# A change to a kernel

A Trainium2 kernel in raw Bass. Each change is traced through the code before it is run; then its result is given, and at the end why.

## The inputs

From the reference program:

~~~python
D_MODEL = 1024
BATCH = 1
SEQ = 512
DEPTH = 1
EPS = 1e-6
NEG_INF = -1e30
FORCE_SCORE = 1e4
N_BRANCH = 3
GMLP_WIDTH = 1024
GMLP_GROUPS = 4
GMLP_GROUP_DIM = GMLP_WIDTH // GMLP_GROUPS
GMLP_CHUNK = 128
NSA_HEADS = 16
NSA_KV_GROUPS = 4
NSA_HEAD_DIM = 64
NSA_HPG = NSA_HEADS // NSA_KV_GROUPS
NSA_Q_WIDTH = NSA_HEADS * NSA_HEAD_DIM
NSA_KV_WIDTH = NSA_KV_GROUPS * NSA_HEAD_DIM
CMP_BLOCK = 32
CMP_STRIDE = 16
CMP_HIDDEN = 256
SEL_BLOCK = 64
SEL_TOP_N = 16
WINDOW = 512
NSA_Q_CHUNK = 64
RNN_WIDTH = 1024
RNN_HEADS = 16
RNN_HEAD_DIM = RNN_WIDTH // RNN_HEADS
CONV_WIDTH = 4
LRU_C = 8.0
D_FF = -(-8 * D_MODEL // (3 * 256)) * 256
IN_SPLITS = (GMLP_WIDTH, GMLP_WIDTH, NSA_Q_WIDTH, 6 * NSA_KV_WIDTH, N_BRANCH * NSA_HEADS, RNN_WIDTH, RNN_WIDTH, N_BRANCH * D_MODEL)
D_IN = sum(IN_SPLITS)
DEPTH_2 = 2
ATT_PATTERNS = ((128, 1), (512, 4), (2048, 16))
N_ATT_GROUPS = 3
ATT_HEADS_PER_GROUP = 4
ATT_HEAD_DIM = 128
ATT_OUT = ATT_HEADS_PER_GROUP * ATT_HEAD_DIM
def setup_inputs(seed=0):
    out = dict(first_inputs(seed))
    for name, value in second_inputs(seed + 1).items():
        if name != "x":
            out[name + "_2"] = value
    return out
def setup_inputs(seed=0):
    import zlib
    import numpy as np
    out = dict(_drawn_inputs(seed))
    spreads = {}
    factors = {'gmlp_ln_g': 2.895,
     'gmlp_ln_b': 3.111,
     'nsa_pe_k': 8.0,
     'rnn_ba': 6.623,
     'rnn_bx': 4.555,
     'norm_w_2': 8.0,
     'b_ada_2': 8.0,
     'ret_gn_w_2': 8.0,
     'final_norm_w_2': 5.71}
    for name, (base, spread) in spreads.items():
        noise = np.random.default_rng([zlib.crc32(name.encode()), seed]).standard_normal(out[name].shape)
        drawn = base * np.exp(spread * noise) if base else spread * noise
        out[name] = __import__('jax').numpy.asarray(drawn.astype(out[name].dtype))
    for name, factor in factors.items():
        out[name] = (out[name] * factor).astype(out[name].dtype)
    return out
~~~

## The kernel

This version passes the check below. Parts that the changes do not touch are left out, as marked.

~~~python
from contextlib import ExitStack
from typing import NamedTuple
import numpy as np
import concourse.bass as bass
from concourse import mybir
ALU = mybir.AluOpType
ACT = mybir.ActivationFunctionType
F32 = mybir.dt.float32
F32R = mybir.dt.float32r
BF16 = mybir.dt.bfloat16
I32 = mybir.dt.int32
AX = mybir.AxisListType.X
P = 128
SEQ = 512
TB = SEQ // P
DM = 1024
KT = DM // P
W = 512
EPS = 1e-6
NEG = -1e30
GROUPS, HPG, DH = 4, 4, 64
CMP_L, CMP_S = 32, 16
NCMP = (SEQ - CMP_L) // CMP_S + 1
# ... lines 24 to 28 left out
LAYERS = 2
AH = 4
NG = 3
RES = 4
RH, RD = 4, 256
IN2 = dict(qa=0, ka=1536, va=3072, za=4608, ret=5120, ga=9216, gr=10240)
V_CONV, V_CONVB, V_BA, V_BX, V_LAM, V_C, V_PEK, V_PEV, V_END = 0, 32, 40, 48, 56, 64, 72, 88, 104
B_ID, B_CAUSAL, B_D1, B_D2, B_CMP = 0, 128, 256, 1152, 1408
B_END = B_CMP + TB * NCMP
C_ID, C_TRIL, C_ANY, C_TH, C_END = 0, 128, 256, 257, 258
# ... lines 39 to 41 left out
TURN.append(2.0 * np.pi - sum(TURN))
PI_IN = 3.1415925
# ... lines 44 to 50 stand in the diff
    u1: int = 0
    h: int = 0
# ... lines 53 to 56 left out
def C(**kw):
    return Counts(**kw)
MERGE = [("gate", C(g=1, u0=1, s=4)), ("proj", C(g=1, u1=1))]
STEPS = [
# ... lines 61 to 84 left out
    ("layer", LAYERS, [
        ("ada", C(g=6, u0=1, u1=1, h=1, l=1)),
        ("norm", C(u0=1, u1=1, h=8, l=8)),
        ("za", C(g=1, u0=1)),
        ("head", AH, [("q", C(g=1, u1=1)), ("k", C(g=1, u0=1)), ("v", C(g=1, u1=1)),
# ... lines 90 to 96 stand in the diff
]
MERGED = {"merge_b": 0, "merge_a": 8, "merge_c": 16, "merge_att": 24, "merge_ret": 32}
# ... lines 99 to 102 left out
VARS = {"norm1": 0, "gmlp": 1, "post1": 2, "norm2": 3, "post2": 4, "layer": 5, "final": 5 + LAYERS * (1 + RH)}
def lay_out(steps, start, prefix, table):
    at = start
# ... lines 106 to 120 left out
def at(name, *turns):
    c, strides = TABLE[name]
    for per, turn in zip(strides, turns, strict=True):
        c = c.plus(per, turn)
    return c
class Chain:
    def __init__(self, eng, sem, turn=0, per=0):
        self.eng, self.sem, self.base, self.per, self.n = eng, sem, turn * per, per, 0
# ... lines 129 to 133 left out
    def link(self, ins):
        self.put(ins)
        self.sync()
    def end(self):
        assert not self.per or self.per == self.n, f"{self.sem}: {self.n} steps, not {self.per}"
def build(nc, a):
    ctx = ExitStack()
    with ctx:
        def sb(name, shape, dt=F32):
            return ctx.enter_context(nc.sbuf_tensor(name, shape, dt))
        def sem(name):
            return ctx.enter_context(nc.semaphore(name))
        raw = sb("raw", [P, 2, 4, W])
        w_split = sb("w_split", [P, 2, 2, 4, W], F32R)
        h_act = sb("h_act", [P, 2, KT, SEQ], F32R)
        y_act = sb("y_act", [P, 2, KT, SEQ], F32R)
        stage = sb("stage", [P, 4, SEQ])
        xres = sb("xres", [P, TB, DM])
        R0 = sb("R0", [P, 4096])
        R2 = sb("R2", [P, 4096])
        merged = sb("merged", [P, KT, SEQ])
        R5 = sb("R5", [P, 2304])
# ... lines 156 to 158 left out
        cb = sb("cb", [P, B_END], BF16)
        cf = sb("cf", [P, C_END])
        small = sb("small", [P, 96])
        PS = ctx.enter_context(nc.psum_tensor("PS", [P, 8, W], F32))
        ident = cf[:, C_ID:C_ID + P]
        ident_b = cb[:, B_ID:B_ID + P]
# ... lines 165 to 167 left out
        qT = R2[:, 0:2048].rearrange("p (h t) -> p h t", h=HPG)
        kT = R2[:, 2048:3072].rearrange("p (b t) -> p b t", b=2)
        Vt = R2[:, 3072:4096].rearrange("p (t n) -> p t n", t=TB)
# ... lines 171 to 178 stand in the diff
        vc = R5[:, 536:664].rearrange("p (g n) -> p g n", g=2)
        Pc = R5[:, 664:664 + 32 * NCMP].rearrange("p (a n) -> p a n", n=NCMP)
        gS = R5[:, 1660:1756].rearrange("p (t n) -> p t n", t=TB)
# ... lines 182 to 192 left out
        row0 = R0[:, :].rearrange("p (t n) -> p t n", t=TB)
        gain_bc = R2[:, 3072:4096]
# ... lines 195 to 202 stand in the diff
        rq = R0[:, 0:2048].rearrange("p (a t) -> p a t", a=4)
        Am = R0[:, 2048:4096].rearrange("p (a t) -> p a t", a=4)
        vv = R2[:, 0:1024].rearrange("p (t n) -> p t n", t=TB)
        zt = R2[:, 1024:2048].rearrange("p (t n) -> p t n", t=TB)
        yr = R2[:, 2048:3072].rearrange("p (t n) -> p t n", t=TB)
        dec = R2[:, 3072:3584]
        gn_bc = R2[:, 3584:3840]
        ss, rstd = small[:, 0:4], small[:, 4:8]
        st6 = small[:, 8:56]
# ... lines 212 to 220 stand in the diff
        (w_hi, w_lo, first_half_done, bank_done, staged, stage_used, hi_made, act_lo, params_in, x_in,
         w1_in, vecs_ps, vecs_ready, x_ready, xn_ready, ss_ready, tr_done, gain_in, merged_ready) = [
            sem(n) for n in """w_hi w_lo first_half_done bank_done staged stage_used hi_made act_lo
            params_in x_in w1_in vecs_ps vecs_ready x_ready xn_ready ss_ready tr_done gain_in
            merged_ready""".split()]
        (pos_in, ang_ready, cs_ready, lam_exp, lam_ready, cond_ready) = [
            sem(n) for n in "pos_in ang_ready cs_ready lam_exp lam_ready cond_ready".split()]
# ... lines 228 to 240 left out
        (aq_ready, ak_ready, av_ready, za_ready, a_s, a_mx, a_exp, a_fac, a_p, a_t, a_pta, a_ptd,
         a_o) = [sem(n) for n in """aq_ready ak_ready av_ready za_ready a_s a_mx a_exp a_fac a_p a_t
            a_pta a_ptd a_o""".split()]
        (ret_in, rprod, rot_ready, vz_ready, rs_ps, am_ready, ro_ps, yr_dve, yr_mul, yr_ready, rtr_ps,
         out_done) = [sem(n) for n in """ret_in rprod rot_ready vz_ready rs_ps am_ready ro_ps
            yr_dve yr_mul yr_ready rtr_ps out_done""".split()]
        (own_start, own_norm, own_nsa, own_gm, own_conv, own_scan, own_y, own_merge, own_ffn, own_ffn2,
         own_post, own_layer, own_lmerge, own_att, own_ret, own_wout, own_final, own_merge_l2, own_merge_c) = [
            sem(n) for n in """dve_start dve_norm dve_nsa dve_gmlp dve_conv dve_scan dve_y dve_merge
# ... lines 250 to 255 stand in the diff
        @block.sync
        def _(sp):
            weights = a["weights"]
            for half in range(2):
                sp.dma_start(raw[:, half, :, :].rearrange("p t n -> p (t n)"),
                             weights[0, half]).then_inc(raw_in[half], 16)
            with sp.Fori(1, TOTAL.g) as g:
                for half in range(2):
                    sp.wait_ge(w_lo, 2 * g + half - 1)
# ... lines 265 to 275 left out
        def _(pool):
# ... lines 277 to 294 left out
            with pool.Fori(0, 2) as gp:
                pool.wait_ge(kc2_ready, gp + 1)
                for kvn, v0 in enumerate((V_PEK, V_PEV)):
                    for lp in range(CMP_L // 2):
# ... lines 299 to 311 stand in the diff
            pool.dma_start(ws, a["gmlp_ws"].rearrange("g t s -> t g s")).then_inc(gm_in, 16)
# ... lines 313 to 317 left out
            pool.wait_ge(act_lo, at("merge_b.gate", 0).l)
            pool.memset(R5[:, 0:2048], 0.0).then_inc(bd_zero, 1)
# ... lines 320 to 339 left out
            with pool.Fori(0, LAYERS) as l:
# ... lines 341 to 345 left out
                with pool.Fori(0, AH) as h:
# ... lines 347 to 353 stand in the diff
                    pool.wait_ge(y_ready, AH * l + AH)
                    pool.dma_start(dec, a["decay"][bass.ds(h, 1), :, :].rearrange("a p n -> (a p) n")
# ... lines 356 to 376 left out
        def _(act):
# ... lines 378 to 382 left out
            def release(s, sem_, value):
                act.wait_ge(sem_, value)
                act.sem_inc(set_free[s], 1)
# ... lines 386 to 390 left out
            def deviation(k):
                act.wait_ge(var_ready, k + 1)
                act.activation(rstd, rstd, ACT.Sqrt).then_inc(dev_ready, 1)
# ... lines 394 to 399 left out
            def skip(c):
                split_hi(c.g + 1, 0)
                split_hi(c.g + 1, 1)
# ... lines 403 to 439 left out
            with act.Fori(0, 2) as gp:
# ... lines 441 to 471 left out
                act.activation(R5[:, 0:248], PS[:, 4, 0:248], ACT.Gelu_apprx_tanh).then_inc(h1_ready, 1)
                act.wait_ge(kcvc_ps, gp + 1)
                act.activation(kcT[0:64, :], PS[0:64, 5, 0:NCMP], ACT.Copy)
                act.activation(kcT[64:128, :], PS[0:64, 5, NCMP:2 * NCMP], ACT.Copy)
# ... lines 476 to 509 stand in the diff
                split_hi(c.g + n + 1, 0)
                for tb in range(TB):
                    act.wait_ge(bank_done, 4 * (c.g + n) + tb + 1)
# ... lines 513 to 588 left out
            with act.Fori(0, LAYERS) as l:
# ... lines 590 to 605 left out
                with act.Fori(0, AH) as h:
                    it = AH * l + h
                    for name, S, to, done, scale in (("q", 1, qa, aq_ready, 128 ** -0.5),
# ... lines 609 to 611 left out
                        for g in range(NG):
                            act.wait_ge(bank_done, 4 * c.g + g + 1)
                            act.activation(to[:, g, :].rearrange("p (r i) -> p r i", r=RES),
                                           PS[:, 4 * S + g, :].rearrange("p (i r) -> p r i", r=RES),
# ... lines 616 to 621 stand in the diff
                        act.wait_ge(bank_done, 4 * c.g + r + 1)
# ... lines 623 to 659 stand in the diff
                merged_hi(c, 24 + 16 * l + 16)
                skip(c)
# ... lines 662 to 665 left out
        def _(dve):
            def split_lo(g, half):
                dve.wait_ge(w_hi, 2 * g + half + 1)
                dve.tensor_tensor(w_split[:, 1, half, :, :], raw[:, half, :, :],
                                  w_split[:, 0, half, :, :].bitcast(F32), ALU.subtract).then_inc(w_lo, 1)
            def skip(c):
                split_lo(c.g + 1, 0)
                split_lo(c.g + 1, 1)
            def low(dst, src, high):
                dve.tensor_tensor(dst, src, high.bitcast(F32), ALU.subtract).then_inc(act_lo, 1)
            def release(s, sem_, value):
                dve.wait_ge(sem_, value)
                dve.sem_inc(set_free[s], 1)
# ... lines 679 to 783 left out
            with dve.Fori(0, 2) as gp:
# ... lines 785 to 794 left out
                own.link(dve.reduce_max(cm[:, 0, :].rearrange("p (b a) -> p b a", b=2), scores, AX))
# ... lines 796 to 809 stand in the diff
                dve.wait_ge(v_ready, 2 * gp + 2)
# ... lines 811 to 813 left out
                own.link(dve.tensor_scalar(fac_c[:, :, 0, :], fac_c[:, :, 0, :], cf[:, C_ANY:C_ANY + 1], None,
# ... lines 815 to 844 stand in the diff
            own = Chain(dve, own_gm)
# ... lines 846 to 971 left out
            with dve.Fori(0, LAYERS) as l:
# ... lines 973 to 991 left out
                dve.sem_inc(set_free[1], 1)
# ... lines 993 to 996 left out
                skip(at("layer.za", l))
# ... lines 998 to 1027 stand in the diff
                        ya.rearrange("p (i r) -> p i r", r=RES),
                        PS[:, 6, :].rearrange("p (r i) -> p i r", r=RES),
# ... lines 1030 to 1035 left out
                with dve.Fori(0, RH) as h:
# ... lines 1037 to 1042 left out
                    for b in range(2):
                        dve.wait_ge(bank_done, 4 * c.g + 2 * b + 2)
                        if b:
                            dve.wait_ge(rot_ready, 4 * it + 2)
                        for k, (bank, tab) in enumerate(((0, cos), (1, sin), (1, cos), (0, sin))):
                            dve.tensor_tensor(Am[:, k, :], PS[:, 2 * b + bank, :], tab, ALU.mult
# ... lines 1049 to 1055 stand in the diff
                        n = SEQ - j * P
                        dve.tensor_tensor(Am[:, j, 0:n], PS[:, j, 0:n], dec[:, 0:n], ALU.mult
# ... lines 1058 to 1068 left out
                    invert(own, VARS["layer"] + (1 + RH) * l + 1 + h)
                    for tb in range(TB):
# ... lines 1071 to 1082 stand in the diff
                own = Chain(dve, own_wout, l, 8)
                merged_lo(c)
                for n in range(2):
                    split_lo(c.g + n + 1, 0)
                    for tb in range(TB):
                        dve.wait_ge(bank_done, 4 * (c.g + n) + tb + 1)
# ... lines 1089 to 1101 left out
        def _(pe):
            def mm(out, lhsT, rhs, start, stop):
                return pe.matmul(out, lhsT, rhs, start=start, stop=stop, skip_group_check=True)
            def group(c, S, tile, feat=True, n=4, width=W, kph=(4, 4), wait=True, bank0=0):
                if wait:
                    pe.wait_ge(set_free[S], (c.u0, c.u1)[S])
                total = sum(kph)
                passes = ((0, 0), (0, 1), (1, 0)) if feat else ((0, 0), (1, 0), (0, 1))
                for half in range(2):
                    pe.wait_ge(w_lo, 2 * c.g + half + 1)
                    ks = range(kph[half])
                    order = [(k, j) for k in ks for j in range(n)] if half == 0 else \
                        [(k, j) for j in range(n) for k in ks]
                    for k, j in order:
                        kt = half * kph[0] + k
                        for x, (wp, ap) in enumerate(passes):
                            first, final = kt == 0 and x == 0, kt == total - 1 and x == 2
                            out = PS[:, 4 * S + bank0 + j, 0:width]
                            if feat:
                                last = mm(out, tile.w(w_split[:, wp, half, k, :], j), tile.a(ap, kt, j), first, final)
                            else:
                                last = mm(out, tile.a(ap, kt, j), w_split[:, wp, half, k, 0:width], first, final)
                        if half == 1 and k == kph[1] - 1:
# ... lines 1125 to 1130 stand in the diff
                def a(self, part, kt, j):
                    return self.buf[:, part, kt, :]
# ... lines 1133 to 1137 left out
                def a(self, part, kt, j):
                    return self.pick(self.buf[:, part, kt, :], j)
# ... lines 1140 to 1163 left out
            with pe.Fori(0, 2) as gp:
# ... lines 1165 to 1188 left out
                for g in range(2):
                    mm(PS[:, 6 + g, 0:16 * NCMP], ident_b,
                       cmask.unsqueeze(2).to_broadcast([P, TB, HPG, NCMP]), True, False)
                    for qb in range(TB):
                        for hp in range(HPG):
                            lo = (HPG * qb + hp) * NCMP
                            last = mm(PS[:, 6 + g, lo:lo + NCMP],
# ... lines 1196 to 1224 stand in the diff
                    if u == 0:
                        pe.wait_ge(pc_ready, gp + 1)
                    else:
                        pe.wait_ge(pct_ready, 8 * gp + u)
# ... lines 1229 to 1260 stand in the diff
                group(c.plus(C(g=n)), n, Hr, feat=False)
            pe.wait_ge(gm_masked, 1)
            pe.wait_ge(set_free[0], at("gmlp_w").u0)
            for g in range(4):
                last = pe.transpose(PS[:, 0, g * P:(g + 1) * P], ws[:, g, :], ident)
            last.then_inc(gw_ps, 1)
# ... lines 1267 to 1318 left out
            with pe.Fori(0, LAYERS) as l:
                c = at("layer.ada", l)
                pe.wait_ge(act_lo, c.l + 1)
                for n in range(6):
                    group(c.plus(C(g=n)), n // 4, cond, feat=False, n=1, wait=n % 4 == 0, bank0=n % 4)
                c = at("layer.norm", l)
                norm_transposes(c, 3 * TB + TB * l)
                pe.wait_ge(act_lo, c.l + KT)
                group(at("layer.za", l), 0, H)
                with pe.Fori(0, AH) as h:
# ... lines 1329 to 1338 stand in the diff
                        b0 = 2 * (r % 2)
                        d1 = B_D1 + (RES - 1 - r) * P
                        mm(PS[:, b0, :], qa[:, 0, r * P:(r + 1) * P], ka[:, 0, :], True, False)
                        mm(PS[:, b0, :], ident_b, cb[:, d1:d1 + W], False, True)
                        mm(PS[:, b0 + 1, 0:256], ident_b, cb[:, B_D2:B_D2 + 256], True, False)
                        for g in (1, 2):
                            last = mm(PS[:, b0 + 1, (g - 1) * P:g * P], qa[:, g, r * P:(r + 1) * P],
                                      ka[:, g, r * P:(r + 1) * P], False, True)
                        last.then_inc(a_s, 1)
                    def transposes(r):
                        pe.wait_ge(a_p, RES * it + r + 1)
                        if r:
                            pe.wait_ge(a_pta, RES * it + r)
# ... lines 1352 to 1358 stand in the diff
                        pe.wait_ge(a_ptd, RES * it + r + 1)
                        for kb in range(6):
                            v = va[:, 0, kb, :] if kb < 4 else va[:, kb - 3, r, :]
                            last = mm(PS[:, 6, r * P:(r + 1) * P], v, PTa[r % 2][:, kb * P:(kb + 1) * P],
                                      kb == 0, kb == 5)
# ... lines 1364 to 1372 stand in the diff
                    values(RES - 1)
                merge("layer.merge_att", l, kph=(2, 2))
# ... lines 1375 to 1381 stand in the diff
                        for x in range(2):
# ... lines 1383 to 1389 stand in the diff
                        for j in range(tb + 1):
# ... lines 1391 to 1401 stand in the diff
                pe.wait_ge(act_lo, c.l + 4)
# ... lines 1403 to 1408 left out
        for half, k in enumerate((4, kts - 4) if kts > 4 else (2, 2)):
# ... lines 1410 to 1416 left out
    for gp in range(2):
# ... lines 1418 to 1519 left out
~~~

## The check

Each version is built for the chip and then run in the instruction-level simulator with its race detector on. The run must end, and the outputs must be finite and agree with the reference within bounds. A version can fail by a data race, a semaphore race, a deadlock, NaN or inf, wrong values, a read of memory that it has not written, or a refusal by the build. The simulator fills memory that was never written with NaN and refuses most reads of bytes that still belong to an earlier tile.

## Change 1, to the kernel above

~~~diff
--- before.py
+++ after.py
@@ -44,7 +44,10 @@
 VEC_ROWS = (("rnn_conv_w", V_CONV, 32), ("rnn_conv_b", V_CONVB, 8), ("rnn_ba", V_BA, 8),
             ("rnn_bx", V_BX, 8), ("rnn_lam", V_LAM, 8), ("c_2", V_C, 8), ("nsa_pe_k", V_PEK, 16),
             ("nsa_pe_v", V_PEV, 16))
-NSA_OWN, LAYER_OWN, ATT_OWN, RET_OWN = 37, 9, 2, 9
+NSA_OWN, LAYER_OWN, ATT_OWN, RET_OWN = 69, 9, 2, 9
+def item(i):
+    return i // (4 * TB), i // (2 * TB) % 2, i // 2 % TB, i % 2
+ITEMS = HPG * 2 * TB * 2
 class Counts(NamedTuple):
     g: int = 0
     u0: int = 0
@@ -90,7 +93,7 @@
                       ("att", C(u0=1, u1=1, l=1))]),
         ("merge_att", 2, MERGE),
         ("ret", RH, [("qk", C(g=1, u0=1)), ("vz", C(g=1, u1=1)), ("scores", C(u0=1)),
-                     ("out", C(u1=1)), ("tr", C(u0=1, h=2, l=2))]),
+                     ("out", C(u1=1)), ("z", C(u0=1)), ("tr", C(u1=1, h=2, l=2))]),
         ("merge_ret", 2, MERGE),
         ("w_out", C(g=2, u0=1, u1=1, h=4, l=4)),
     ]),
@@ -171,8 +174,8 @@
         M1 = merged[:, :, :].rearrange("p a b -> p (a b)")
         kc2 = M1[:, 0:2048].rearrange("p (a g t) -> p a g t", a=2, g=2)
         flat = M1[:, 2048:2048 + 2 * 16 * 2 * NCMP].rearrange("p (a l g n) -> p a l g n", a=2, l=16, g=2)
-        Pn = M1[:, 0:2048].rearrange("p (s b k) -> p s b k", s=2, b=2)
-        PTn = M1[:, 2048:4096].rearrange("p (s b k) -> p s b k", s=2, b=2)
+        Pn = M1[:, 0:2048].rearrange("p (s k) -> p s k", s=4)
+        PTn = M1[:, 2048:4096].rearrange("p (s k) -> p s k", s=4)
         h1 = R5[:, 0:248].rearrange("p (a h n) -> p a h n", a=2, h=2)
         w2 = R5[:, 248:504].rearrange("p (a h n) -> p a h n", a=2, h=2)
         kcT = R5[:, 504:504 + NCMP]
@@ -195,8 +198,8 @@
         mod_bc = R2[:, 0:3072].rearrange("p (a n) -> p a n", a=3)
         qa = R0[:, 0:1536].rearrange("p (g t) -> p g t", g=NG)
         ka = R0[:, 1536:3072].rearrange("p (g t) -> p g t", g=NG)
-        PTa = [R0[:, 3072:3840], R5[:, 1536:2304]]
-        Pa = [R5[:, 0:768], R5[:, 768:1536]]
+        PTa = [R0[:, 3072:3840], R5[:, 0:768]]
+        Pa = [M1[:, r * 768:(r + 1) * 768] for r in range(RES)]
         va = R2[:, 0:1536].rearrange("p (g r n) -> p g r n", g=NG, r=RES)
         zs = R2[:, 1536:3584].rearrange("p (h t) -> p h t", h=AH)
         ya = R2[:, 3584:4096]
@@ -212,9 +215,7 @@
         mv = small[:, 56:64]
         c8 = small[:, 64:72]
         nc8 = small[:, 72:80]
-        nmx = small[:, 80:84].rearrange("p (s b) -> p s b", s=2)
-        lsum = small[:, 84:88].rearrange("p (s b) -> p s b", s=2)
-        fac = small[:, 88:92].rearrange("p (s b) -> p s b", s=2)
+        nmx, lsum, fac = small[:, 80:84], small[:, 84:88], small[:, 88:92]
         cm = sb("cm", [P, 3, 32])
         raw_in = [sem("raw_in0"), sem("raw_in1")]
         set_free = [sem("set0_free"), sem("set1_free")]
@@ -250,6 +251,7 @@
             dve_ffn dve_ffn_last dve_post dve_layer dve_lmerge dve_att dve_ret dve_wout dve_final
             dve_merge_ret dve_merge_c""".split()]
         var_ready, dev_ready = sem("var_ready"), sem("dev_ready")
+        v_done = sem("v_done")
         x_back, stats_done = sem("x_back"), sem("stats_done")
         root_in, root_ready = sem("root_in"), sem("root_ready")
         block = ctx.enter_context(nc.Block())
@@ -299,13 +301,12 @@
                         span = kc2[:, kvn, :, 2 * lp:2 * lp + CMP_S * (NCMP - 1) + 1:CMP_S]
                         pe_l = vecs[:, v0 + lp:v0 + lp + 1].unsqueeze(2).to_broadcast([P, 2, NCMP])
                         pool.tensor_tensor(flat[:, kvn, lp, :, :], span, pe_l, ALU.add).then_inc(flat_ready, 1)
-                for m in range(32):
-                    nk = (m % TB + 1) * P
-                    pool.wait_ge(fac_ready, 32 * gp + m + 1)
-                    for b in range(2):
-                        pool.tensor_tensor(Pn[:, m % 2, b, 0:nk], Pn[:, m % 2, b, 0:nk],
-                                           fac[:, m % 2, b:b + 1].to_broadcast([P, nk]), ALU.mult
-                                           ).then_inc(p_ready, 1)
+                for i in range(ITEMS):
+                    nk = (item(i)[2] + 1) * P
+                    pool.wait_ge(fac_ready, ITEMS * gp + i + 1)
+                    pool.tensor_tensor(Pn[:, i % 4, 0:nk], Pn[:, i % 4, 0:nk],
+                                       fac[:, i % 4:i % 4 + 1].to_broadcast([P, nk]), ALU.mult
+                                       ).then_inc(p_ready, 1)
             pool.wait_ge(h1_ps, 2)
             pool.dma_start(ln_bc[:, 0, :], a["gmlp_ln_g"].partition_broadcast(P)).then_inc(gm_in, 16)
             pool.dma_start(ln_bc[:, 1, :], a["gmlp_ln_b"].partition_broadcast(P)).then_inc(gm_in, 16)
@@ -347,7 +348,7 @@
                     it = AH * l + h
                     for r in range(RES):
                         pool.wait_ge(a_fac, RES * it + r + 1)
-                        pool.tensor_tensor(Pa[r % 2], Pa[r % 2], fac[:, r % 2, 0:1].to_broadcast([P, 768]),
+                        pool.tensor_tensor(Pa[r], Pa[r], fac[:, r:r + 1].to_broadcast([P, 768]),
                                            ALU.mult).then_inc(a_p, 1)
                 with pool.Fori(0, RH) as h:
                     it = RH * l + h
@@ -476,34 +477,34 @@
                 act.activation(R5[0:NCMP, 536:664], PS[0:NCMP, 6, 0:128], ACT.Copy).then_inc(kcvc_ready, 1)
                 act.wait_ge(cmp_sub, gp + 1)
                 act.activation(Pc, Pc, ACT.Exp).then_inc(cmp_exp, 1)
-                def pt_evac(m):
-                    act.wait_ge(t_ready, 32 * gp + m + 1)
-                    nk = (m % TB + 1) * P
-                    act.activation(PTn[:, m % 2, 0, 0:nk], PS[:, 4, 0:nk], ACT.Copy).then_inc(pt_act, 1)
+                def exps(i):
+                    nk = (item(i)[2] + 1) * P
+                    act.wait_ge(mx_ready, ITEMS * gp + i + 1)
+                    if i >= 4:
+                        act.wait_ge(t_ready, ITEMS * gp + i - 3)
+                    act.activation(Pn[:, i % 4, 0:nk], PS[:, i % 4, 0:nk], ACT.Exp, bias=nmx[:, i % 4:i % 4 + 1],
+                                   accum_out=lsum[:, i % 4:i % 4 + 1]).then_inc(exp_done, 1)
                 def o_hi(hp):
                     act.wait_ge(o_ps, 4 * gp + hp + 1)
                     act.activation(y_act[:, 0, bass.ds(4 * gp + hp, 1), :], PS[:, 6:7, :],
                                    ACT.Copy).then_inc(hi_made, 1)
-                for m in range(32):
-                    nk = (m % TB + 1) * P
-                    act.wait_ge(mx_ready, 32 * gp + m + 1)
-                    if m >= 2:
-                        act.wait_ge(t_ready, 32 * gp + m - 1)
-                    for b in range(2):
-                        last = act.activation(Pn[:, m % 2, b, 0:nk], PS[:, 2 * (m % 2) + b, 0:nk], ACT.Exp,
-                                              bias=nmx[:, m % 2, b:b + 1],
-                                              accum_out=lsum[:, m % 2, b:b + 1])
-                    last.then_inc(exp_done, 1)
-                    if m:
-                        pt_evac(m - 1)
-                    if m % 4 == 0:
-                        act.wait_ge(pct_ps, 8 * gp + m // 4 + 1)
+                exps(0)
+                exps(1)
+                for i in range(ITEMS):
+                    hp, g, qb, b = item(i)
+                    if i + 2 < ITEMS:
+                        exps(i + 2)
+                    if i % 8 == 0:
+                        act.wait_ge(pct_ps, 8 * gp + i // 8 + 1)
                         act.activation(PcT[0:NCMP, :], PS[0:NCMP, 7, :], ACT.Copy).then_inc(pct_ready, 1)
-                    if m % 8 == 0 and m:
-                        o_hi(m // 8 - 1)
-                release(0, exp_done, 32 * gp + 32)
-                pt_evac(31)
-                o_hi(3)
+                    if b == 0:
+                        act.wait_ge(t_ready, ITEMS * gp + i + 1)
+                        nk = (qb + 1) * P
+                        act.activation(PTn[:, i % 4, 0:nk], PS[:, 4, 0:nk], ACT.Copy).then_inc(pt_act, 1)
+                    if i % 16 == 0 and i:
+                        o_hi(hp - 1)
+                release(0, exp_done, ITEMS * gp + ITEMS)
+                o_hi(HPG - 1)
             merge("merge_b")
             c = at("gmlp_v")
             for n in range(2):
@@ -616,6 +617,16 @@
                                            ACT.Copy, scale=scale).then_inc(done, 1)
                         release(S, done, NG * it + NG)
                         split_hi(c.g + 1, 1)
+                    def exps(r):
+                        act.wait_ge(a_mx, RES * it + r + 1)
+                        act.activation(Pa[r], PS[:, 2 * (r % 2):2 * (r % 2) + 2, :]
+                                       .rearrange("p a b -> p (a b)")[:, 0:768], ACT.Exp,
+                                       bias=nmx[:, r:r + 1], accum_out=lsum[:, r:r + 1]).then_inc(a_exp, 1)
+                    def pt_evac(r):
+                        act.wait_ge(a_t, RES * it + r + 1)
+                        act.activation(PTa[r % 2][:, 0:W], PS[:, 4, :], ACT.Copy).then_inc(a_pta, 1)
+                    exps(0)
+                    exps(1)
                     c = at("layer.head.v", l, h)
                     split_hi(c.g + 1, 0)
                     for r in range(RES):
@@ -623,37 +634,30 @@
                         act.activation(va[:, :, r, :], PS[:, 4 + r, 0:NG * P].rearrange("p (g n) -> p g n", g=NG),
                                        ACT.Copy).then_inc(av_ready, 1)
                     release(1, av_ready, RES * it + RES)
+                    exps(2)
+                    exps(3)
+                    pt_evac(0)
+                    release(0, a_exp, RES * it + RES)
+                    for r in range(1, RES):
+                        pt_evac(r)
                     split_hi(c.g + 1, 1)
-                    def pt_evac(r):
-                        act.wait_ge(a_t, RES * it + r + 1)
-                        act.activation(PTa[r % 2][:, 0:W], PS[:, 4, :], ACT.Copy).then_inc(a_pta, 1)
-                    for r in range(RES):
-                        act.wait_ge(a_mx, RES * it + r + 1)
-                        if r >= 2:
-                            act.wait_ge(a_t, RES * it + r - 1)
-                        act.activation(Pa[r % 2], PS[:, 2 * (r % 2):2 * (r % 2) + 2, :]
-                                       .rearrange("p a b -> p (a b)")[:, 0:768], ACT.Exp,
-                                       bias=nmx[:, r % 2, 0:1], accum_out=lsum[:, r % 2, 0:1]
-                                       ).then_inc(a_exp, 1)
-                        if r:
-                            pt_evac(r - 1)
-                    release(0, a_exp, RES * it + RES)
-                    pt_evac(RES - 1)
                 merge("layer.merge_att", l)
                 with act.Fori(0, RH) as h:
                     it = RH * l + h
                     skip(at("layer.ret.qk", l, h))
                     c = at("layer.ret.vz", l, h)
+                    act.wait_ge(v_done, it + 1)
+                    act.activation(vv, PS[:, 4:8, 0:RD], ACT.Copy).then_inc(vz_ready, 1)
+                    release(1, vz_ready, 2 * it + 1)
+                    deviation(VARS["layer"] + (1 + RH) * l + 1 + h)
                     split_hi(c.g + 1, 0)
                     act.wait_ge(bank_done, 4 * c.g + 4)
-                    act.activation(vv, PS[:, 4:8, 0:RD], ACT.Copy).then_inc(vz_ready, 1)
-                    act.activation(zt, PS[:, 4:8, RD:2 * RD], ACT.Silu).then_inc(vz_ready, 1)
-                    release(1, vz_ready, 2 * it + 2)
+                    act.activation(zt, PS[:, 0:4, RD:2 * RD], ACT.Silu).then_inc(vz_ready, 1)
+                    release(0, vz_ready, 2 * it + 2)
                     split_hi(c.g + 1, 1)
-                    deviation(VARS["layer"] + (1 + RH) * l + 1 + h)
                     for b in range(2):
                         act.wait_ge(rtr_ps, 2 * it + b + 1)
-                        act.activation(y_act[:, 0, bass.ds(2 * h + b, 1), :], PS[:, b:b + 1, :],
+                        act.activation(y_act[:, 0, bass.ds(2 * h + b, 1), :], PS[:, 4 + b:5 + b, :],
                                        ACT.Copy).then_inc(hi_made, 1)
                 merge("layer.merge_ret", l)
                 c = at("layer.w_out", l)
@@ -796,14 +800,23 @@
                 for b in range(2):
                     ins = dve.tensor_tensor(Pc4[:, b], scores[:, b], over(0)[:, b], ALU.subtract)
                 ins.then_inc(cmp_sub, 1)
-                def maxima(m):
-                    nk = (m % TB + 1) * P
-                    dve.wait_ge(s_ready, 32 * gp + m + 1)
-                    if m >= 2:
-                        dve.wait_ge(exp_done, 32 * gp + m - 1)
-                    dve.reduce_max(nmx[:, m % 2, :], PS[:, 2 * (m % 2):2 * (m % 2) + 2, 0:nk], AX,
-                                   negate=True).then_inc(mx_ready, 1)
+                def maxima(i):
+                    nk = (item(i)[2] + 1) * P
+                    dve.wait_ge(s_ready, ITEMS * gp + i + 1)
+                    if i >= 4:
+                        dve.wait_ge(exp_done, ITEMS * gp + i - 3)
+                    dve.reduce_max(nmx[:, i % 4:i % 4 + 1], PS[:, i % 4, 0:nk], AX, negate=True
+                                   ).then_inc(mx_ready, 1)
+                def factor(i):
+                    hp, g, qb, b = item(i)
+                    one = fac[:, i % 4:i % 4 + 1]
+                    gate = 3 * (HPG * g + hp) + 1 + b
+                    dve.wait_ge(exp_done, ITEMS * gp + i + 1)
+                    own.link(dve.reciprocal(one, lsum[:, i % 4:i % 4 + 1]))
+                    dve.tensor_tensor(one, one, gS[:, qb, gate:gate + 1], ALU.mult).then_inc(fac_ready, 1)
                 maxima(0)
+                maxima(1)
+                maxima(2)
                 dve.wait_ge(cmp_exp, gp + 1)
                 own.link(dve.reduce_sum(cm[:, 1, :], Pc, AX))
                 own.link(dve.reciprocal(cm[:, 2, :], cm[:, 1, :]))
@@ -815,30 +828,25 @@
                                            ALU.mult))
                 dve.tensor_tensor(Pc, Pc, cm[:, 2, :].unsqueeze(2).to_broadcast([P, 32, NCMP]),
                                   ALU.mult).then_inc(pc_ready, 1)
-                def pt_evac(m):
-                    nk = (m % TB + 1) * P
-                    dve.wait_ge(t_ready, 32 * gp + m + 1)
-                    dve.tensor_copy(PTn[:, m % 2, 1, 0:nk], PS[:, 5, 0:nk]).then_inc(pt_dve, 1)
                 def o_lo(hp):
                     dve.wait_ge(hi_made, c.h + hp + 1)
                     to = bass.ds(4 * gp + hp, 1)
                     low(y_act[:, 1, to, :], PS[:, 6:7, :], y_act[:, 0, to, :])
-                for m in range(32):
-                    if m < 31:
-                        maxima(m + 1)
-                    dve.wait_ge(exp_done, 32 * gp + m + 1)
-                    if m >= 2:
-                        dve.wait_ge(p_ready, 2 * (32 * gp + m - 1))
-                    col = 3 * (m // TB % 2 * 4 + m // 8)
-                    own.link(dve.reciprocal(fac[:, m % 2, :], lsum[:, m % 2, :]))
-                    dve.tensor_tensor(fac[:, m % 2, :], fac[:, m % 2, :], gS[:, m % TB, col + 1:col + 3],
-                                      ALU.mult).then_inc(fac_ready, 1)
-                    if m:
-                        pt_evac(m - 1)
-                    if m % 8 == 0 and m:
-                        o_lo(m // 8 - 1)
-                pt_evac(31)
-                o_lo(3)
+                factor(0)
+                factor(1)
+                for i in range(ITEMS):
+                    hp, g, qb, b = item(i)
+                    if i + 3 < ITEMS:
+                        maxima(i + 3)
+                    if i + 2 < ITEMS:
+                        factor(i + 2)
+                    if b == 1:
+                        dve.wait_ge(t_ready, ITEMS * gp + i + 1)
+                        nk = (qb + 1) * P
+                        dve.tensor_copy(PTn[:, i % 4, 0:nk], PS[:, 5, 0:nk]).then_inc(pt_dve, 1)
+                    if i % 16 == 0 and i:
+                        o_lo(hp - 1)
+                o_lo(HPG - 1)
                 release(1, act_lo, c.l + 4)
                 own.end()
             merge("merge_b", own_merge, True, 0)
@@ -998,30 +1006,33 @@
                 with dve.Fori(0, AH) as h:
                     it = AH * l + h
                     own = Chain(dve, own_att, it, ATT_OWN)
-                    for name in ("q", "k", "v"):
+                    for name in ("q", "k"):
                         skip(at("layer.head." + name, l, h))
                     c = at("layer.head.att", l, h)
                     def maxima(r):
                         dve.wait_ge(a_s, RES * it + r + 1)
-                        if r >= 2:
-                            dve.wait_ge(a_exp, RES * it + r - 1)
-                        dve.reduce_max(nmx[:, r % 2, 0:1], PS[:, 2 * (r % 2):2 * (r % 2) + 2, :]
+                        dve.reduce_max(nmx[:, r:r + 1], PS[:, 2 * (r % 2):2 * (r % 2) + 2, :]
                                        .rearrange("p a b -> p (a b)")[:, 0:768], AX, negate=True
                                        ).then_inc(a_mx, 1)
+                    def factor(r):
+                        dve.wait_ge(a_exp, RES * it + r + 1)
+                        dve.reciprocal(fac[:, r:r + 1], lsum[:, r:r + 1]).then_inc(a_fac, 1)
                     def pt_evac(r):
                         dve.wait_ge(a_t, RES * it + r + 1)
                         dve.tensor_copy(PTa[r % 2][:, W:768], PS[:, 5, 0:256]).then_inc(a_ptd, 1)
                     maxima(0)
-                    for r in range(RES):
-                        if r < RES - 1:
-                            maxima(r + 1)
-                        dve.wait_ge(a_exp, RES * it + r + 1)
-                        if r >= 2:
-                            dve.wait_ge(a_p, RES * it + r - 1)
-                        dve.reciprocal(fac[:, r % 2, 0:1], lsum[:, r % 2, 0:1]).then_inc(a_fac, 1)
-                        if r:
-                            pt_evac(r - 1)
-                    pt_evac(RES - 1)
+                    maxima(1)
+                    factor(0)
+                    factor(1)
+                    split_lo(at("layer.head.v", l, h).g + 1, 0)
+                    maxima(2)
+                    maxima(3)
+                    factor(2)
+                    pt_evac(0)
+                    factor(3)
+                    for r in range(1, RES):
+                        pt_evac(r)
+                    split_lo(at("layer.head.v", l, h).g + 1, 1)
                     dve.wait_ge(a_o, it + 1)
                     dve.wait_ge(za_ready, 4 * l + 4)
                     own.link(dve.tensor_tensor(
@@ -1049,7 +1060,6 @@
                                               ).then_inc(rprod, 1)
                     release(0, rprod, 8 * it + 8)
                     split_lo(c.g + 1, 1)
-                    skip(at("layer.ret.vz", l, h))
                     dve.wait_ge(ret_in, 32 * it + 32)
                     for j in range(TB):
                         dve.wait_ge(rs_ps, TB * it + j + 1)
@@ -1071,12 +1081,13 @@
                         dve.tensor_scalar(yr[:, tb, :], PS[:, 4 + tb, 0:RD], mv[:, 2 * tb:2 * tb + 1],
                                           rstd[:, tb:tb + 1], ALU.subtract, ALU.mult).then_inc(yr_dve, 1)
                     release(1, yr_dve, TB * it + TB)
+                    skip(at("layer.ret.vz", l, h))
                     c = at("layer.ret.tr", l, h)
                     for b in range(2):
                         to = bass.ds(2 * h + b, 1)
                         dve.wait_ge(hi_made, c.h + b + 1)
-                        low(y_act[:, 1, to, :], PS[:, b:b + 1, :], y_act[:, 0, to, :])
-                    release(0, act_lo, c.l + 2)
+                        low(y_act[:, 1, to, :], PS[:, 4 + b:5 + b, :], y_act[:, 0, to, :])
+                    release(1, act_lo, c.l + 2)
                     own.end()
                 merge("layer.merge_ret", own_merge_l2, False, MERGED["merge_ret"] + 16 * l, l)
                 c = at("layer.w_out", l)
@@ -1125,6 +1136,20 @@
                             last.then_inc(bank_done, 1 if j < n - 1 else 5 - n)
                     if half == 0:
                         last.then_inc(first_half_done, 1)
+            def token_part(c, S, tile, lo, width, signal):
+                for half in range(2):
+                    pe.wait_ge(w_lo, 2 * c.g + half + 1)
+                    for k, j in [(k, j) for k in range(4) for j in range(TB)] if half == 0 else \
+                            [(k, j) for j in range(TB) for k in range(4)]:
+                        for x, (wp, ap) in enumerate(((0, 0), (1, 0), (0, 1))):
+                            last = mm(PS[:, 4 * S + j, lo:lo + width], tile.a(ap, 4 * half + k, j),
+                                      w_split[:, wp, half, k, lo:lo + width],
+                                      half + k + x == 0, half == 1 and k == 3 and x == 2)
+                        if signal and half == 1 and k == 3:
+                            last.then_inc(bank_done, 1)
+                    if signal and half == 0:
+                        last.then_inc(first_half_done, 1)
+                return last
             class feat_of:
                 def __init__(self, buf):
                     self.buf = buf
@@ -1196,29 +1221,24 @@
                                       qT[64 * g:64 * g + 64, hp, qb * P:(qb + 1) * P],
                                       kcT[64 * g:64 * g + 64, :], False, True)
                 last.then_inc(cmp_ps, 1)
-                def where(m):
-                    return m // 8, m // TB % 2, m % TB
-                def scores(m):
-                    hp, g, qb = where(m)
-                    if m >= 2:
-                        pe.wait_ge(exp_done, 32 * gp + m - 1)
+                def scores(i):
+                    hp, g, qb, b = item(i)
+                    if i >= 4:
+                        pe.wait_ge(exp_done, ITEMS * gp + i - 3)
                     nk = (qb + 1) * P
-                    for b in range(2):
-                        bank = 2 * (m % 2) + b
-                        mm(PS[:, bank, 0:nk], qT[64 * g:64 * g + 64, hp, qb * P:nk],
-                           kT[64 * g:64 * g + 64, b, 0:nk], True, False)
-                        last = mm(PS[:, bank, nk - P:nk], ident_b, cb[:, B_CAUSAL:B_CAUSAL + P], False, True)
-                    last.then_inc(s_ready, 1)
-                def transposes(m):
-                    hp, g, qb = where(m)
-                    pe.wait_ge(p_ready, 2 * (32 * gp + m + 1))
-                    if m:
-                        pe.wait_ge(pt_act, 32 * gp + m)
-                        pe.wait_ge(pt_dve, 32 * gp + m)
-                    for b in range(2):
-                        for kb in range(qb + 1):
-                            last = pe.transpose(PS[:, 4 + b, kb * P:(kb + 1) * P],
-                                                Pn[:, m % 2, b, kb * P:(kb + 1) * P], ident)
+                    mm(PS[:, i % 4, 0:nk], qT[64 * g:64 * g + 64, hp, qb * P:nk],
+                       kT[64 * g:64 * g + 64, b, 0:nk], True, False)
+                    mm(PS[:, i % 4, nk - P:nk], ident_b, cb[:, B_CAUSAL:B_CAUSAL + P], False, True
+                       ).then_inc(s_ready, 1)
+                def transposed(i):
+                    pe.wait_ge(pt_dve if i % 2 else pt_act, ITEMS // 2 * gp + i // 2 + 1)
+                def transposes(i):
+                    pe.wait_ge(p_ready, ITEMS * gp + i + 1)
+                    if i >= 2:
+                        transposed(i - 2)
+                    for kb in range(item(i)[2] + 1):
+                        last = pe.transpose(PS[:, 4 + i % 2, kb * P:(kb + 1) * P],
+                                            Pn[:, i % 4, kb * P:(kb + 1) * P], ident)
                     last.then_inc(t_ready, 1)
                 def cmp_transposes(u):
                     hp, g = u // 2, u % 2
@@ -1229,32 +1249,31 @@
                     for qb in range(TB):
                         last = pe.transpose(PS[0:NCMP, 7, qb * P:(qb + 1) * P], Pc[:, 16 * g + HPG * qb + hp, :], ident)
                     last.then_inc(pct_ps, 1)
-                def values(m):
-                    hp, g, qb = where(m)
+                def values(i):
+                    hp, g, qb, b = item(i)
                     o = PS[64 * g:64 * g + 64, 6, :]
-                    if qb == 0:
+                    if i % 8 == 0:
                         if g == 0 and hp:
                             pe.wait_ge(act_lo, c.l + hp)
-                        pe.wait_ge(pct_ready, 8 * gp + m // 4 + 1)
+                        pe.wait_ge(pct_ready, 8 * gp + i // 8 + 1)
                         mm(o, vc[0:NCMP, g, :], PcT[0:NCMP, :], True, False)
-                    pe.wait_ge(pt_act, 32 * gp + m + 1)
-                    pe.wait_ge(pt_dve, 32 * gp + m + 1)
-                    for b in range(2):
-                        for kb in range(qb + 1):
-                            last = mm(o[:, qb * P:(qb + 1) * P], Vt[:, kb, (2 * b + g) * 64:(2 * b + g + 1) * 64],
-                                      PTn[:, m % 2, b, kb * P:(kb + 1) * P], False, True)
-                    if qb == TB - 1 and g == 1:
+                    transposed(i)
+                    for kb in range(qb + 1):
+                        last = mm(o[:, qb * P:(qb + 1) * P], Vt[:, kb, (2 * b + g) * 64:(2 * b + g + 1) * 64],
+                                  PTn[:, i % 4, kb * P:(kb + 1) * P], False, True)
+                    if i % 16 == 15:
                         last.then_inc(o_ps, 1)
-                scores(0)
-                for m in range(32):
-                    if m < 31:
-                        scores(m + 1)
-                    if m % 4 == 0:
-                        cmp_transposes(m // 4)
-                    transposes(m)
-                    if m:
-                        values(m - 1)
-                values(31)
+                for i in range(3):
+                    scores(i)
+                for i in range(ITEMS):
+                    if i + 3 < ITEMS:
+                        scores(i + 3)
+                    if i % 8 == 0:
+                        cmp_transposes(i // 8)
+                    transposes(i)
+                    if i:
+                        values(i - 1)
+                values(ITEMS - 1)
             merge("merge_b")
             c = at("gmlp_v")
             for n in range(2):
@@ -1329,10 +1348,8 @@
                     it = AH * l + h
                     group(at("layer.head.q", l, h), 1, H, n=NG)
                     group(at("layer.head.k", l, h), 0, H, n=NG)
-                    group(at("layer.head.v", l, h), 1, residues, feat=False, width=NG * P)
                     c = at("layer.head.att", l, h)
                     pe.wait_ge(set_free[0], c.u0)
-                    pe.wait_ge(set_free[1], c.u1)
                     def scores(r):
                         if r >= 2:
                             pe.wait_ge(a_exp, RES * it + r - 1)
@@ -1352,7 +1369,7 @@
                             pe.wait_ge(a_ptd, RES * it + r)
                         for kb in range(6):
                             last = pe.transpose(PS[:, 4 + kb // 4, kb % 4 * P:(kb % 4 + 1) * P],
-                                                Pa[r % 2][:, kb * P:(kb + 1) * P], ident)
+                                                Pa[r][:, kb * P:(kb + 1) * P], ident)
                         last.then_inc(a_t, 1)
                     def values(r):
                         pe.wait_ge(a_pta, RES * it + r + 1)
@@ -1364,9 +1381,12 @@
                         if r == RES - 1:
                             last.then_inc(a_o, 1)
                     scores(0)
+                    scores(1)
+                    group(at("layer.head.v", l, h), 1, residues, feat=False, width=NG * P)
+                    scores(2)
+                    scores(3)
+                    pe.wait_ge(set_free[1], c.u1)
                     for r in range(RES):
-                        if r < RES - 1:
-                            scores(r + 1)
                         transposes(r)
                         if r:
                             values(r - 1)
@@ -1375,7 +1395,9 @@
                 with pe.Fori(0, RH) as h:
                     it = RH * l + h
                     group(at("layer.ret.qk", l, h), 0, H)
-                    group(at("layer.ret.vz", l, h), 1, Hr, feat=False)
+                    c = at("layer.ret.vz", l, h)
+                    pe.wait_ge(set_free[1], c.u1)
+                    token_part(c, 1, Hr, 0, RD, False).then_inc(v_done, 1)
                     pe.wait_ge(rot_ready, 4 * it + 4)
                     pe.wait_ge(set_free[0], at("layer.ret.scores", l, h).u0)
                     for j in range(TB):
@@ -1383,7 +1405,6 @@
                             last = mm(PS[:, j, 0:SEQ - j * P], rq[:, 2 + x, j * P:(j + 1) * P],
                                       rq[:, x, j * P:SEQ], x == 0, x == 1)
                         last.then_inc(rs_ps, 1)
-                    pe.wait_ge(vz_ready, 2 * it + 2)
                     pe.wait_ge(set_free[1], at("layer.ret.out", l, h).u1)
                     for tb in range(TB):
                         pe.wait_ge(am_ready, TB * it + tb + 1)
@@ -1391,11 +1412,13 @@
                             last = mm(PS[:, 4 + tb, 0:RD], Am[:, j, (tb - j) * P:(tb - j + 1) * P], vv[:, j, :],
                                       j == 0, j == tb)
                         last.then_inc(ro_ps, 1)
-                    pe.wait_ge(set_free[0], at("layer.ret.tr", l, h).u0)
+                    pe.wait_ge(set_free[0], at("layer.ret.z", l, h).u0)
+                    token_part(at("layer.ret.vz", l, h), 0, Hr, RD, RD, True)
+                    pe.wait_ge(set_free[1], at("layer.ret.tr", l, h).u1)
                     pe.wait_ge(yr_ready, TB * it + TB)
                     for b in range(2):
                         for tb in range(TB):
-                            last = pe.transpose(PS[:, b, tb * P:(tb + 1) * P], yr[:, tb, b * P:(b + 1) * P], ident)
+                            last = pe.transpose(PS[:, 4 + b, tb * P:(tb + 1) * P], yr[:, tb, b * P:(b + 1) * P], ident)
                         last.then_inc(rtr_ps, 1)
                 merge("layer.merge_ret", l)
                 c = at("layer.w_out", l)
~~~

### Trace

1. Hunks in order.
- Constants: `NSA_OWN` 37→69; `item(i)`, `ITEMS`=64.
- STEPS: `ret` gains `z` (u0); `tr` moves from u0 to u1.
- Views: `Pn`/`PTn` become four slots of 512; `Pa` becomes four 768-wide slots in `M1`; `PTa[1]` becomes R5[0:768].
- `nmx`, `lsum`, `fac`: four columns each. New semaphore `v_done`.
- Pool: 64 NSA products; attention products on `Pa[r]`.
- ACT: `exps` runs ahead by two; attention reordered around the v evacuation; `vv` and `zt` split.
- DVE: `maxima` and `factor` run ahead; `split_lo` of v spread out; `skip` of vz moved later; tr reads banks 4 and 5.
- PE: `token_part`, per-item NSA, reordered attention, retention split into v and z passes.

2. Constants. Before, 32 reciprocals were linked with 5 other links: 37. Now `own.link(dve.reciprocal(...))` runs 64 times: 69. `item` gives i//16, i//8%2, i//2%4, i%2, so `ITEMS`=4·2·4·2=64. The last item is (3,1,3,1). `gate = 3*(HPG*g+hp)+1+b` reproduces the former `col+1+b`.

3. NSA score banks. `scores(i)` writes bank i%4 and waits `exp_done` ≥ 64gp+i-3, thus exp(i-4). That exp waited for maximum i-4. First trip: scores 0, 1, 2 fill banks 0..2, then scores(3) fills bank 3. At i=20, scores(23) reuses bank 3 after exp(19). For gp=1, set 0 is released only by `release(0, exp_done, ITEMS*gp+ITEMS)`. No reader is left in those banks.

4. NSA small columns and `Pn`. Can `fac[i%4]` be overwritten while Pool reads it, now that the `p_ready` wait is gone? `factor(i)` waits exp(i). For i≥4, exp(i) waits `t_ready` ≥ 64gp+i-3, hence transposes(i-4), which waited for product i-4. The same chain protects `lsum` and the `Pn` slot. `nmx[i%4]` is protected by maxima's own wait on exp(i-4). Reciprocal to multiply is a linked chain. Closed.

5. NSA transposes. Items alternate between bank 4 (ACT) and bank 5 (DVE). `transposed(i)` waits 32gp+i//2+1 on the semaphore of that parity, and each parity has exactly 32 increments. transposes(20) waits item 18, the last reader of bank 4. The copy into `PTn[20%4]` waits transposes(20), issued after values(19), which is later than values(16). TensorE matmuls complete in program order by the Trainium skill's page on TensorE. Last trip: values(63) waits `pt_dve` 32gp+32.

6. Can the lookahead block? PE trip i needs exp(i-1) for scores(i+3); ACT issued that at trip i-3. Product i needs factor(i), which DVE issues at trip i-2. ACT at trip i issues exp(i+2), needing score i+2 from PE trip i-1 and transposes(i-2). At i=16, PE does cmp_transposes(2), transposes(16), values(15), raising `o_ps`. ACT evacuates transpose 16 and then runs `o_hi(0)`; DVE runs `o_lo(0)` after maxima(19) and factor(18), both supplied. values(16) comes at PE trip 17 and waits `act_lo`. There is no cycle. At the start maxima 0..2 precede `cmp_exp`, but scores 0..2 do not need `pc_ready`.

7. `PcT` is rewritten after cmp_transposes(u), issued behind values(8(u-1)); that closes its reuse. `gS` is read by factor(0) after the compressed factor block, still in the place behind its existing waits. `Pn` and `PTn` keep their former extents in `M1`.

8. Attention storage. `Pa` spans M1[0:3072]. Its first ACT write follows `a_mx`, hence DVE's earlier reads of `merged` and PE's scores. `merge_att` rebuilds `merged` once transposes are behind it; its body is left out, but `merge_ret` passes `False` as the continuing merge. R5[0:768] was formerly `Pa[0]`, so `PTa[1]` claims no bytes that attention did not already own.

9. Attention order. PE runs scores 0 and 1, group v, scores 2 and 3, then transposes. Group v needs `w_lo` of v, made by `skip` of k before maxima(0). ACT makes exp 0 and 1, then v hi half 0 and the v evacuation, then exp 2 and 3. DVE's factor 0 and 1 need only exp 0 and 1; its `split_lo` half 0 needs ACT's `split_hi`, waiting on PE's first half. scores(2) waits exp(0). factor(3), after pt_evac(0), needs exp(3), which ACT issues before its own pt_evac(0). The late `split_lo` half 1 matches ACT's late `split_hi` half 1. The cycle does not form.

10. Attention reuse. The next head's exp(0) overwrites `Pa[0]` and `lsum[0]`. It waits for the new `a_mx`, hence new PE scores issued after all old transposes, and a DVE maximum after the old reciprocals and the linked output product. `PTa[0]` at r=2 waits transposes(2), which follow values(0).

11. Retention counters. Set 0 per head: qk, scores, z, with z released by ACT at `vz_ready` 2it+2. Set 1: vz, out, tr, released by ACT at 2it+1, by DVE at `yr_dve`, by DVE at `act_lo`. Each next increment follows a PE wait on the one before, so two engines do not compete for one threshold. The release of scores is not printed; the former tr wait needed that same count.

12. `token_part`. v writes columns 0:256 of banks 4..7 and raises only `v_done`. z writes 256:512 of banks 0..3; in half 1, k=3 occurs once per j, giving four `bank_done` increments and one `first_half_done`. `split_hi(c.g+1,0)` is issued only after deviation. Its hidden wait is presumably on `first_half_done`, which now comes from z, so the weights survive the first pass. Each bank starts with x=k=half=0, once.

13. Retention deadlock test. ACT copies `vv`, releases set 1, and serves `deviation` before touching z. PE out therefore completes, DVE forms `var_ready`, and z needs only the set 0 release of scores. DVE's `skip` of vz comes after `yr_dve`; ACT's hi halves follow z. PE tr waits set 1 and `yr_ready`, and neither needs that skip. Progress holds.

14. Removed wait: `pe.wait_ge(vz_ready, 2*it+2)` once put `zt` before `out`, hence before `yr_dve`. Now `zt` may finish after `yr_dve`. Does Pool's product with `zt` wait on `vz_ready` itself? Those lines are left out, so this cannot be settled. `vv` itself is covered by set_free[1], released after `vz_ready` 2it+1. Reuse of `zt` in the next head is ordered through `yr_ready`, the transposes and `rtr_ps`.

15. Banks in tr. PE writes 4 and 5 after DVE's `yr_dve` release; ACT and DVE then read `PS[:, 4+b]` in turn through `hi_made`, so no two engines share a bank.

16. Weighing. No printed line yields a certain fault. The riskiest new access is the late write of `zt` against Pool's unprinted gate product; a missing wait there would be a data race. The riskiest printed reuse, the four NSA slots, closes at `act.wait_ge(t_ready, ITEMS * gp + i - 3)`. A pass is expected.

Verdict before the run: it passes the check (chance of passing: 74 in 100).

### Result

The version passed the check.

## Why change 1 passed

A near version failed with a data race:

~~~text
PsumBankConflict: PSUM bank conflict (core 0): DVE READ(PS) and the earlier PE WRITE(PS) both use PSUM bank 4, partitions 0-31, and nothing orders them: the earlier instruction is PE instruction #7576 and engine DVE is only synchronized with PE instructions through #7566.
Prior Instruction I-10886 :  PE Matmult wait:S[w_lo]>=R[PE_tmp_10738] out=[dt.float32@PS_set+2304:[[4096, 128], [1, 256]]] in=[dt.float32r@w_split_set+256:[[8192, 128], [1, 256]], dt.float32r@h_act_set:[[8192, 128], [1, 128]]] start_tensor_calc=True stop_tensor_calc=False tile_size=(128, 128) tile_position=(0, 0) 
[cut]
~~~

From that version to this one (the hunks that bear on the fault; one other is left out):

~~~diff
--- before.py
+++ after.py
@@ -94,5 +94,5 @@
         ("merge_att", 2, MERGE),
         ("ret", RH, [("qk", C(g=1, u0=1)), ("vz", C(g=1, u1=1)), ("scores", C(u0=1)),
-                     ("out", C(u1=1)), ("tr", C(u0=1, h=2, l=2))]),
+                     ("out", C(u1=1)), ("z", C(u0=1)), ("tr", C(u1=1, h=2, l=2))]),
         ("merge_ret", 2, MERGE),
         ("w_out", C(g=2, u0=1, u1=1, h=4, l=4)),
@@ -653,9 +653,10 @@
                     split_hi(c.g + 1, 0)
                     act.wait_ge(bank_done, 4 * c.g + 4)
-                    act.activation(zt, PS[:, 4:8, RD:2 * RD], ACT.Silu).then_inc(vz_ready, 1)
+                    act.activation(zt, PS[:, 0:4, RD:2 * RD], ACT.Silu).then_inc(vz_ready, 1)
+                    release(0, vz_ready, 2 * it + 2)
                     split_hi(c.g + 1, 1)
                     for b in range(2):
                         act.wait_ge(rtr_ps, 2 * it + b + 1)
-                        act.activation(y_act[:, 0, bass.ds(2 * h + b, 1), :], PS[:, b:b + 1, :],
+                        act.activation(y_act[:, 0, bass.ds(2 * h + b, 1), :], PS[:, 4 + b:5 + b, :],
                                        ACT.Copy).then_inc(hi_made, 1)
                 merge("layer.merge_ret", l)
@@ -1086,6 +1087,6 @@
                         to = bass.ds(2 * h + b, 1)
                         dve.wait_ge(hi_made, c.h + b + 1)
-                        low(y_act[:, 1, to, :], PS[:, b:b + 1, :], y_act[:, 0, to, :])
-                    release(0, act_lo, c.l + 2)
+                        low(y_act[:, 1, to, :], PS[:, 4 + b:5 + b, :], y_act[:, 0, to, :])
+                    release(1, act_lo, c.l + 2)
                     own.end()
                 merge("layer.merge_ret", own_merge_l2, False, MERGED["merge_ret"] + 16 * l, l)
@@ -1412,10 +1413,11 @@
                                       j == 0, j == tb)
                         last.then_inc(ro_ps, 1)
-                    token_part(at("layer.ret.vz", l, h), 1, Hr, RD, RD, True)
-                    pe.wait_ge(set_free[0], at("layer.ret.tr", l, h).u0)
+                    pe.wait_ge(set_free[0], at("layer.ret.z", l, h).u0)
+                    token_part(at("layer.ret.vz", l, h), 0, Hr, RD, RD, True)
+                    pe.wait_ge(set_free[1], at("layer.ret.tr", l, h).u1)
                     pe.wait_ge(yr_ready, TB * it + TB)
                     for b in range(2):
                         for tb in range(TB):
-                            last = pe.transpose(PS[:, b, tb * P:(tb + 1) * P], yr[:, tb, b * P:(b + 1) * P], ident)
+                            last = pe.transpose(PS[:, 4 + b, tb * P:(tb + 1) * P], yr[:, tb, b * P:(b + 1) * P], ident)
                         last.then_inc(rtr_ps, 1)
                 merge("layer.merge_ret", l)
~~~

The easiest place to break is the second retention pass, `token_part(..., RD, RD, True)`, because it comes just after the `out` matmuls. DVE is then still reading banks 4 to 7 through `PS[:, 4 + tb, 0:RD]`. This version sends the pass to set 0, behind `pe.wait_ge(set_free[0], at("layer.ret.z", l, h).u0)`. `("z", C(u0=1))` makes that a wait for the release of the scores banks.

The near version called it with set 1 and no `set_free` wait before it; the message shows only its `w_lo` wait. The message names a PE write at `PS_set+2304`, which is 4·512+256: bank 4, column 256. Its weights start at `w_split_set+256`, so this is the z pass. DVE reads bank 4 while synchronized only through PE #7566, and the write is #7576. Which DVE read it is goes unnamed; likely it is a read of the `out` result, whose `ro_ps` wait covers no later matmul.

Disjoint columns do not help. The rule in the message and in the Trainium skill's PSUM page is bank and 32-partition quadrant, not address.

With z in banks 0 to 3, the `yr` transposes move to banks 4 and 5 behind `at("layer.ret.tr", l, h).u1`. That count needs DVE's `release(1, yr_dve, TB * it + TB)`. ACT frees set 0 at `vz_ready` 2·it+2.

On a chip. No chip run of this version is shown, and a pass in the simulator leaves that open.

The trace in hindsight. The forecast was right. Steps 11 and 12 carry it: the set counts, and z in banks 0 to 3. They never state the hazard the near run shows, z beside DVE's reads of the `out` banks, and step 16 ranks other places as riskiest.

Step 5 is false in "transposes(20), issued after values(19)". Trip 20 issues transposes(20) first and values(19) after it; the values call before transposes(20) is values(18). The slot is still safe, since values(16) is issued at trip 17.

Step 14's doubt about Pool's product with `zt` is settled for the simulator: no race was reported. Steps 8, 11, 12 and 14 leaned partly on left-out lines: the merge body, the scores release, the wait inside `split_hi`, and Pool's product.

To carry over. When a matmul pass is split and its second part moved behind another result, check by PSUM bank and quadrant, not by column, that every engine still reading that result is waited for or that the pass uses freed banks.
